# A change to a kernel

A Trainium2 kernel in raw Bass. Each change is traced through the code before it is run; then its result is given, and at the end why.

## The inputs

From the reference program:

~~~python
D_MODEL = 1024
BATCH = 1
SEQ = 128
DEPTH = 2
DEC_BATCH = 1
DEC_SEQ = 1024
PAST_LEN = 128
GRID_W = 64
EPS = 1e-6
D_A = 512
SHORT_K = 3
EMB_DIM = 33
FILT_ORDER = 64
DECAY_TARGET = 1e-2
FAST_DECAY_PCT = 0.3
SLOW_DECAY_PCT = 1.5
MIN_DECAY = math.log(DECAY_TARGET) / SLOW_DECAY_PCT
MAX_DECAY = math.log(DECAY_TARGET) / FAST_DECAY_PCT
N_HEADS_B = 8
Q_RANK = 256
KV_RANK = 256
NOPE_DIM = 64
ROPE_DIM = 32
V_DIM = 64
ROPE_BASE = 10000.0
D_B = N_HEADS_B * V_DIM
QK_DIM = NOPE_DIM + ROPE_DIM
ATTN_SCALE = 1.0 / math.sqrt(QK_DIM)
Q_BLOCK = 128
D_C = 1024
N_GROUPS_C = 8
G_C = D_C // N_GROUPS_C
N_EVEN = (DEPTH + 1) // 2
N_ODD = DEPTH // 2
IN_E = 4 * D_A + Q_RANK + KV_RANK + ROPE_DIM + D_B
SPLIT_E = [3 * D_A, 4 * D_A, 4 * D_A + Q_RANK, 4 * D_A + Q_RANK + KV_RANK, 4 * D_A + Q_RANK + KV_RANK + ROPE_DIM]
kernel_name = 'hybrid_hyena_mla_fnet_prefix_step'
~~~

The reference program's inputs, by name, type and shape:

~~~text
x_prompt: float32 [1, 128, 1024]
x_sample: float32 [1, 1024, 1024]
c: float32 [1, 1024]
cache_ckv: float32 [1, 1, 128, 256]
cache_krope: float32 [1, 1, 128, 32]
c_ctx: float32 [1024]
norm_g: float32 [2, 1024]
w_mod: float32 [2, 1024, 3072]
b_mod: float32 [2, 3072]
w_in_e: float32 [1, 1024, 3104]
conv_w: float32 [1, 3, 1536]
conv_b: float32 [1, 1536]
filt_w1: float32 [1, 33, 64]
filt_b1: float32 [1, 64]
filt_w2: float32 [1, 64, 64]
filt_b2: float32 [1, 64]
filt_w3: float32 [1, 64, 1024]
hyena_skip: float32 [1, 512]
q_norm_g: float32 [1, 256]
kv_norm_g: float32 [1, 256]
w_uq: float32 [1, 256, 768]
w_ukv: float32 [1, 256, 1024]
w_out_e: float32 [1, 1024, 1024]
w_in_o: float32 [1, 1024, 2048]
fnet_w: float32 [1, 8, 128, 128]
w_out_o: float32 [1, 1024, 1024]
final_g: float32 [1024]
~~~

## The kernel

This version passes the check below. Parts that the changes do not touch are left out, as marked.

~~~python
import math
from contextlib import ExitStack
import numpy as np
import concourse.bass as bass
from concourse import mybir
F32 = mybir.dt.float32
F32R = mybir.dt.float32r
ALU = mybir.AluOpType
ACT = mybir.ActivationFunctionType
P = 128
D = 1024
KT = D // P
LS, LP = 1024, 128
TOK = LS + LP
NT = TOK // P
PROMPT = NT - 1
# ... lines 17 to 20 left out
CA = DA // P
# ... lines 22 to 24 left out
HEADS, NOPE, ROPE, VD, RANK = 8, 64, 32, 64, 256
QK = NOPE + ROPE
SCALE = 1.0 / math.sqrt(QK)
PAST = 128
KEYS = PAST + LS
ALLKEYS = KEYS + LP
KS3 = KEYS // 3
# ... lines 32 to 38 left out
STEP_BANK = [{"q0": 3, "q1": 6, "q2": 7, "k0": 1, "k1": 0, "k2": 2, "k3": 3}, {"q0": 3, "q1": 4, "q2": 5, "k0": 1, "k1": 0, "k2": 2, "k3": 3}]
OUT_BANK = [5, 2, 5, 2, 5, 2, 5, 5, 4]
R_BMOD, R_NG, R_CW, R_CB, R_SKIP, R_ALL = 0, 48, 64, 100, 112, 116
# ... lines 42 to 45 left out
def build(nc, T):
    ctx = ExitStack()
    with ctx:
        place = [0]
        def sb(name, width, also_rounded=False):
            base = (nc.sbuf_base + 63) // 64 * 64 + 4 * place[0]
            place[0] += (width + 7) // 8 * 8
            plain = nc.alloc_sbuf_tensor_at(name, [P, width], F32, offset=base)
            return (plain, nc.alloc_sbuf_tensor_at(name + "_r", [P, width], F32R, offset=base)) if also_rounded else plain
        def sem(name):
            return ctx.enter_context(nc.semaphore(name))
        def sems(name, n):
            return [sem(f"{name}{i}") for i in range(n)]
        def split(ap, a):
            return ap.rearrange("p (a b) -> p a b", a=a)
        H, H_r = sb("H", 18432, True)
        H2 = 9216
        SCR, SCR_r = sb("SCR", 9600, True)
        WR, WR_r = sb("WR", 5120, True)
        KV, KV_r = sb("KV", 12544, True)
        WX, WX_r = sb("WX", 1024, True)
        KR_, VR = KV[:, 0:7424], KV[:, 7424:12544]
        bank = ctx.enter_context(nc.psum_tensor("bank", [P, 8, 512], F32))
# ... lines 69 to 82 left out
        rope_q = sb("rope_q", LS)
        kro = split(sb("kro", 10 * ROPE)[:, :], 10)
        krs = split(sb("krs", 8 * ROPE)[:, :], 8)
        krr = split(sb("krr", 10 * ROPE)[:, :], 10)
        fw1 = sb("fw1", FO)
        fw2 = sb("fw2", FO)
        fb = sb("fb", 2)
        fw3 = sb("fw3", 2 * DA)
        tp = split(sb("tp", 2 * P)[:, :], 2)
        tpi = split(sb("tpi", 2 * P)[:, :], 2)
        ssq = sb("ssq", 3 * NT)
        rstd = sb("rstd", 3 * NT)
        ssq2 = sb("ssq2", 2 * NT)
        rstd2 = sb("rstd2", 2 * NT)
# ... lines 97 to 104 stand in the diff
        mod_rows2 = LATS[0:2, 0:6 * P]
        hT = [split(H_r[:, a:a + KT * TOK], KT) for a in (0, H2)]
        h_tmp = [KR_[:, 512 * i:512 * (i + 1)] for i in range(4)]
        w_lat_raw = split(VR[:, 0:KT * LAT], KT)
        w_lat = [split(WR_r[:, 768:5120], KT), split(KV_r[:, 7424:7424 + KT * LAT], KT)]
        sd = H[:, 0:NT * 2 * DA].rearrange("p (t s n) -> p t s n", t=NT, s=2)
        zz = H[:, H2:H2 + NK * 4 * DA].rearrange("p (k q n) -> p k q n", k=NK, q=4)
        yT = split(H[:, 0:KT * TOK], KT)
        y1T = split(SCR[:, 0:KT * TOK], KT)
        wo_raw = [split(H[:, a:a + KT * D], KT) for a in (H2, 0)]
        wo_hi = [[KV_r[:, D * k:D * (k + 1)] for k in range(KT)], [H_r[:, D * k:D * (k + 1)] for k in range(KT, 2 * KT)]]
        wo_lo = [[SCR_r[:, 4096 + D * k:4096 + D * (k + 1)] for k in range(5)] + [WX_r[:, :], WR_r[:, 0:D], WR_r[:, D:2 * D]],
                 [H_r[:, D * k:D * (k + 1)] for k in range(KT)]]
        y_in = [yT, y1T]
# ... lines 119 to 122 left out
        u1 = SCR[:, 0:TOK]
        vt = SCR[:, TOK:2 * TOK]
        x0 = SCR[:, 2 * TOK:3 * TOK]
        ga = SCR[:, 3 * TOK:4 * TOK]
        gb = SCR[:, 4 * TOK:5 * TOK]
        f_z = KR_[:, 4864:4864 + TOK]
        f_x = KR_[:, 6144:6144 + TOK]
        f_r = KR_[:, 0:TOK]
        f_h = [split(SCR[:, 1024 * i:1024 * (i + 1)], 2) for i in range(2)]
        f_mag = [split(SCR[:, 2048 + 1024 * i:3072 + 1024 * i], 2) for i in range(2)]
        norm_rows = WX[0:1, 0:2 * DA]
        ks = split(SCR[:, 0:2048], 4)
        vs = split(SCR[:, 2048:4096], 4)
        kp = split(SCR[:, 4096:6144], 4)
        vp = split(SCR[:, 6144:8192], 4)
# ... lines 138 to 147 stand in the diff
        o_raw = [split(WR[:, 1024 * i:1024 * (i + 1)], KT) for i in (0, 2)]
        o_lo = [split(WR_r[:, 1024 * i:1024 * (i + 1)], KT) for i in (0, 2)]
        o_hi = [split(WR_r[:, 1024 * i:1024 * (i + 1)], KT) for i in (1, 3)]
        decay = [WR[:, 2048 + DA * t:2048 + DA * (t + 1)] for t in range(6)] + [VR[:, 4608:5120], SCR[:, 8832:8832 + DA], WX[:, 0:DA]]
        tf = [WR[:, 2048 * i:2048 * (i + 1)].rearrange("p (q n k) -> p q n k", q=4, n=NK) for i in range(2)]
# ... lines 153 to 165 stand in the diff
        vtm = split(VR[:, 0:NT * DA], NT)
        vall = split(VR[:, :], 10)
        uT = VR[:, 0:TOK]
        sg = VR[:, TOK:2 * TOK]
        ab = split(VR[:, 2304:4608], NT)
        xo = split(KV[:, 0:NT * D], NT)
        fgb = KV[:, 9216:10240]
# ... lines 173 to 178 stand in the diff
        yt = KR_[:, 5676:6828]
        cg = SCR[:, 9216:9472]
        tlp = split(KR_[:, 7084:7340], 2)
        consts_made = sem("consts_made")
        vec_in, small_in, wlat_in, ckc_in = sem("vec_in"), sem("small_in"), sem("wlat_in"), sem("ckc_in")
# ... lines 184 to 191 left out
        kr_rot, kr_T, kr_cp = sem("kr_rot"), sem("kr_T"), sem("kr_cp")
# ... lines 193 to 199 left out
        dec_in, fh_mm, fh_made, fh_zero, sd_made = (sem(n) for n in ("dec_in", "fh_mm", "fh_made", "fh_zero", "sd_made"))
        nrm_mm, nrm_made, nrm_cp, nrm_T, sd_diff, z_in = (sem(n) for n in ("nrm_mm", "nrm_made", "nrm_cp", "nrm_T", "sd_diff", "z_in"))
        tf_in = sems("tf_in", 2)
        k_mm, k_cp, v_mm, v_cp, kp_made, z_made = (sem(n) for n in ("k_mm", "k_cp", "v_mm", "v_cp", "kp_made", "z_made"))
        fh_mag = sem("fh_mag")
        ti_in, vx_in, i_mm, i_done = sems("ti_in", 2), sems("vx_in", 2), sem("i_mm"), sem("i_done")
        wv_in, wq_in, v_all_mm, v_all_cp = sem("wv_in"), sems("wq_in", 2), sem("v_all_mm"), sem("v_all_cp")
# ... lines 207 to 213 stand in the diff
        y_his, y_los = sem("y_his"), sem("y_los")
        uw_his, uw_los, gw_his, gw_los = sem("uw_his"), sem("uw_los"), sem("gw_his"), sem("gw_los")
        g_mm, g_add = sem("g_mm"), sem("g_add")
        tl_in = sem("tl_in")
# ... lines 218 to 223 left out
        dve_done, pool_done = sem("dve_done"), sem("pool_done")
        block = ctx.enter_context(nc.Block())
        class Chain:
            def __init__(self, eng, s):
                self.eng, self.s, self.n, self.i, self.per, self.k = eng, s, 0, None, 0, 0
            def loop(self, i, per):
                self.i, self.per, self.k = i, per, 0
# ... lines 231 to 243 left out
        def _(sp):
            sp.dma_start(vec_rows[0:R_ALL, :], T["vecs"]).then_inc(vec_in, 16)
            sp.dma_start(cond_rows[0:16, :], T["cond"]).then_inc(vec_in, 16)
            for d, src in ((fw1[0:EMB, :], T["f_w1"]), (fw2[0:FO, :], T["f_w2"]), (fb[0:FO, :], T["f_b"]), (f_z[0:EMB, :], T["zT"])):
                sp.dma_start(d, src).then_inc(z_in, 16)
            for i in range(3):
                sp.dma_start(wm[i], T["w_mod"][i]).then_inc(wm_in[i], 16)
            for t in range(NT):
                src = T["x_prompt"] if t == PROMPT else T["x_sample"][t * P:(t + 1) * P, :]
                sp.dma_start(xs[:, t, :], src).then_inc(x_in[t], 16)
# ... lines 254 to 273 left out
            def w_load(j, ahead, used, c):
                src = T["w_in"][j, ahead:CA][bass.ds(c, 1)].rearrange("a p k n -> p a k n")
                sp.wait_ge(d_mm, c * 5 + (used + 1))
                sp.dma_start(w_raw[j % 3].unsqueeze(1), src).then_inc(wr_in[j], 16)
            def m_load(m, ahead, c):
                src = T["w_mod2"][ahead:CA, m][bass.ds(c, 1)].rearrange("a p k n -> p a k n")
                sp.wait_ge(wm_used, c * 3 + (6 + m + 3 * ahead))
                sp.dma_start(wm2.unsqueeze(1), src).then_inc(wm_in[0], 16)
# ... lines 282 to 297 left out
            for a, b in ((0, 6), (6, 7), (7, 8)):
                sp.dma_start(decay[a] if b == a + 1 else WR[:, 2048:5120], T["decay"][:, a:b, :].rearrange("p t n -> p (t n)")).then_inc(dec_in, 16)
# ... lines 300 to 302 left out
            sp.dma_start(tf[0], T["tf"][0]).then_inc(tf_in[0], 16)
            sp.dma_start(w_v, T["w_v"]).then_inc(wv_in, 16)
            sp.wait_ge(fh_made, 4)
            sp.dma_start(tf[1], T["tf"][1]).then_inc(tf_in[1], 16)
# ... lines 307 to 312 stand in the diff
            sp.wait_ge(z_made, NK + 1)
            for s in (2, 3):
                sp.dma_start(ti[s], T["ti"][:, s]).then_inc(ti_in[1], 16)
            for m in (sp_v, sp_x, sp_g):
                sp.wait_ge(m, 16 * (CA + 1))
            for c in range(2):
                sp.dma_start(vf_in[c], T["sp_v"][c]).then_inc(vx_in[c], 16)
                sp.dma_start(xg_in[c], T["sp_x"][c]).then_inc(vx_in[c], 16)
            for c in range(2, CA):
                sp.wait_ge(i_done, c - 1)
# ... lines 323 to 331 stand in the diff
            with sp.Fori(1, HEADS // 2) as i:
                for s in range(2):
                    sp.wait_ge(pj_mm, i * 14 + (7 * s - 7))
                    sp.dma_start(w_q[s].unsqueeze(1), T["w_q"][bass.ds(i * 2 + s, 1)].rearrange("a p k n -> p a k n")).then_inc(wq_in[s], 16)
                    sp.dma_start(w_k[s].unsqueeze(1), T["w_k"][bass.ds(i * 2 + s, 1)].rearrange("a p k n -> p a k n")).then_inc(wq_in[s], 16)
                sp.wait_ge(o_cp, i * 18 + 1)
                sp.dma_start(sgate.unsqueeze(1), T["sp_g"][bass.ds(i, 1)].rearrange("a p n -> p a n")).then_inc(sg_in, 16)
            sp.wait_ge(o_cp, NT * HEADS + 1)
            def x_load(t):
                src = T["x_prompt"] if t == PROMPT else T["x_sample"][t * P:(t + 1) * P, :]
                sp.dma_start(xr[t % 4], src).then_inc(x_in[t], 16)
# ... lines 343 to 357 left out
            with sp.Fori(1, GROUPS) as i:
                for j in range(2):
                    sp.wait_ge((u_mm, gt_mm)[j], i)
                    sp.dma_start(o_raw[j].unsqueeze(1), T["w_io"][j, bass.ds(i, 1)].rearrange("a p k n -> p a k n")).then_inc(ow_in[j], 16)
                    if j == 0:
                        sp.wait_ge(csw_mm, i)
                        sp.dma_start(fw.unsqueeze(1), T["fnet_w"][bass.ds(i, 1)].rearrange("a p n -> p a n")).then_inc(fw_in, 16)
# ... lines 365 to 371 left out
            for t in range(NT):
                sp.wait_ge(out_ready, t + 1)
                dst = T["y_prompt"] if t == PROMPT else T["y_sample"][t * P:(t + 1) * P, :]
                sp.dma_start(dst, xo[:, t, :]).then_inc(st_out, 16)
# ... lines 376 to 378 left out
        def _(pe):
            def product(out, pairs):
                for n, (l, r) in enumerate(pairs):
                    last = nc.tensor.matmul(out, l, r, start=(n == 0), stop=(n == len(pairs) - 1))
                return last
            def product3(out, pairs):
                return product(out, [(l[a], r[b]) for l, r in pairs for a, b in ((0, 0), (0, 1), (1, 0))])
            pe.wait_ge(consts_made, 3)
# ... lines 387 to 396 left out
            for n in range(6):
# ... lines 398 to 403 left out
                product(bank[0:2, n % 3, :], [(cond[:, k, :], wm[n % 3][:, k, :]) for k in range(KT)]).then_inc(wm_used, 1)
# ... lines 405 to 452 left out
            with pe.Fori(0, CA) as c:
                for j in range(5):
# ... lines 455 to 465 left out
                    if j in (0, 1, 3):
# ... lines 467 to 475 left out
                        product(bank[0:2, 7, 0:2 * P], [(cond[:, k, :], wm2[:, k, :]) for k in range(KT)]).then_inc(wm_used, 1)
# ... lines 477 to 480 left out
                    if j == 2:
# ... lines 482 to 489 left out
                        nc.tensor.transpose(bank[:, 6, 0:P], vt[:, LS:TOK], ident[:, :]).then_inc(v_T6, 1)
# ... lines 491 to 503 left out
            for t in range(NT):
                if t >= 3:
                    pe.wait_ge(fh_made, t - 2)
# ... lines 507 to 512 left out
            pe.wait_ge(fh_made, NT)
            pe.wait_ge(sd_made, NT)
            pe.wait_ge(sd_diff, NT)
            for kt in range(NK):
                s = kt % 2
                pe.wait_ge(tf_in[s], 16 * (kt // 2 + 1))
                if kt:
                    pe.wait_ge(k_cp, kt)
# ... lines 521 to 523 left out
                if kt:
                    pe.wait_ge(v_cp, kt)
# ... lines 526 to 540 left out
            def inverse(c, kts):
                b0 = (4, 0)[c % 2]
# ... lines 543 to 547 left out
                if kts[-1] == NK - 1:
                    product(bank[:, b0 + 2, 0:P], [(yp[:, q, c * P:(c + 1) * P], tpi[:, q, :]) for q in range(2)]).then_inc(i_mm, 1)
# ... lines 550 to 559 left out
            for c in range(2, CA):
                pe.wait_ge(i_done, c - 1)
                inverse(c, range(NK))
            pe.wait_ge(i_done, CA - 1)
            pe.wait_ge(wv_in, 16)
            def gate_row(l, n, b):
                pe.wait_ge(dg_made, 4 * l + n + 1)
                nc.tensor.matmul(bank[:, b, :], ones[:, :], diag[l][n % 2], start=True, stop=True).then_inc(dg_mm, 1)
            for t in range(10):
                if t >= 2:
                    pe.wait_ge(v_all_cp, t - 1)
                product(bank[:, 6 + t % 2, :], [(keysT[:, k, t * P:(t + 1) * P], w_v[:, k, :]) for k in range(2)]).then_inc(v_all_mm, 1)
                if t % 2 and t < 8:
# ... lines 573 to 579 stand in the diff
                for s in range(2):
                    def project(s, *steps):
                        for name in steps:
                            if name == STEPS[s][0]:
                                pe.wait_ge(wq_in[s], i * 32 + 32)
                            if name == "q2" and s:
                                pe.wait_ge(o_cp, i * 18 + 8)
                            if name == "k2" and s:
                                pe.wait_ge(o_cp, i * 18 + 7)
                            if name == "k3":
                                pe.wait_ge(pj_q, i * 6 + (3 * s + 1))
                            n = int(name[1])
                            wt, src, m = (w_q[s], cqT, P) if name[0] == "q" else (w_k[s], keysT, NOPE)
                            a, w = KS3 * n, KS3 if n < 3 else P
                            product(bank[0:m, STEP_BANK[s][name], 0:w], [(wt[:, k, 0:m], src[:, k, a:a + w]) for k in range(2)]).then_inc(pj_mm, 1)
                    def scores(t):
                        if t >= 2:
# ... lines 597 to 616 stand in the diff
                                last = nc.tensor.transpose(bank[:, 3 * (t % 2) + n - 7, KS3:KS3 + P], px[t % 2][:, n * P:(n + 1) * P], ident[:, :])
                            last.then_inc(pt_mm_d, 1)
                        if t == 0:
                            pe.wait_ge(pj_q, i * 6 + (3 * s + 3))
                        for n in range(7 if t < PROMPT else 1):
                            last = nc.tensor.transpose(bank[:, 6 + n // 4, n % 4 * P:(n % 4 + 1) * P], px[t % 2][:, n * P:(n + 1) * P], ident[:, :])
                        last.then_inc(pt_mm_a, 1)
                    def outputs(s, t):
                        u = 9 * s + t
                        pe.wait_ge(pt_cp_a, i * 18 + (u + 2))
                        if t == 7:
                            pe.wait_ge(o_cp, i * 18 + (u + 1))
                            if s == 0:
                                pe.wait_ge(pj_q, i * 6 + 6)
# ... lines 631 to 643 stand in the diff
                        project(0, "q1", "q2", "k3")
                    else:
                        outputs(0, PROMPT - 1)
                        outputs(0, PROMPT)
                    pe.wait_ge(pj_k, i * 8 + (4 * s + 4))
                    scores(1)
                    probs_T(0)
                    for t in range(1, NT):
# ... lines 652 to 659 left out
                        if t == 1 and s == 0:
                            pe.wait_ge(v_pair, i + 1)
# ... lines 662 to 667 left out
            pe.wait_ge(o_cp, NT * HEADS + 1)
# ... lines 669 to 694 left out
            def fourier(g, first=False, final=False):
# ... lines 696 to 752 left out
                product(bank[:, 7, 0:P], [(ab[:, PROMPT, q * P:(q + 1) * P], tlp[:, q, :]) for q in range(2)]).then_inc(y_mm, 1)
# ... lines 754 to 760 left out
        def _(act):
# ... lines 762 to 768 left out
            def layer_input():
                for e in range(24):
# ... lines 771 to 777 left out
                    nc.scalar.activation(tmp, bank[:, 1 + e % 6, 0:w], ACT.Identity, scale=gsc[:, k, grp:grp + 1],
                                         bias=modc[:, k, grp:grp + 1]).then_inc(h_full, 1)
# ... lines 780 to 782 left out
            def next_input(t):
# ... lines 784 to 786 left out
                for k in range(KT):
                    last = nc.scalar.activation(xr[t % 4][:, k * P:(k + 1) * P], bank[:, 6 - 2 * (t % 2) + k // 4, k % 4 * P:(k % 4 + 1) * P], ACT.Identity,
                                                scale=gsc[:, 8 + k, grp:grp + 1], bias=modc[:, 24 + k, grp:grp + 1])
# ... lines 790 to 827 left out
            nc.scalar.copy(w_lat[0], w_lat_raw).then_inc(wl_hi, 1)
            for n in range(6):
                act.wait_ge(wm_used, n + 1)
                nc.scalar.copy(mod_rows[:, n * 512:(n + 1) * 512], bank[0:2, n % 3, :]).then_inc(mr_cp, 1)
            act.wait_ge(mod_made, 2)
            layer_input()
            def w_split_hi(j, c, used):
# ... lines 835 to 837 left out
                nc.scalar.copy(w_hi[j % 3], w_raw[j % 3]).then_inc(w_his, 1)
            act.wait_ge(l_T, 1)
            nc.scalar.copy(keysT[:, :, 0:P], split(bank[:, 6, 0:2 * P], 2)).then_inc(l_cp, 1)
            for t in range(NT + 1):
                if t < NT:
# ... lines 843 to 845 left out
                    for j in range(2):
                        last = nc.scalar.activation(junk_l[j], bank[:, 2 * (t % 2) + j, 0:RANK], ACT.Square,
                                                    accum_out=ssq2[:, 2 * t + j:2 * t + j + 1])
                    last.then_inc(l_sq, 1)
                if t:
                    act.wait_ge(l_T, t + 1)
                    src = bank[:, 4 + (t - 1) % 2, :].rearrange("p (a k n) -> p a k n", a=2, k=2)
                    nc.scalar.copy(cqT[:, :, (t - 1) * P:t * P], src[:, 0])
                    nc.scalar.copy(keysT[:, :, t * P:(t + 1) * P], src[:, 1]).then_inc(l_cp, 1)
# ... lines 855 to 857 left out
            nc.scalar.copy(kT[1][64:96, :], bank[0:ROPE, 0:3, :].rearrange("p a n -> p (a n)")[:, 0:ALLKEYS]).then_inc(kr_cp, 1)
            def spill(c, ready, n, buf, dst, s):
                act.wait_ge(ready, c + n)
                act.dma_start(T[dst][bass.ds(c, 1)].rearrange("a p n -> p a n"), buf.unsqueeze(1)).then_inc(s, 16)
# ... lines 862 to 864 left out
            def mod_row(c, m):
                act.wait_ge(wm_used, c * 3 + (7 + m))
                nc.scalar.copy(mod_rows2[:, 2 * P * m:2 * P * (m + 1)], bank[0:2, 7, 0:2 * P]).then_inc(mr_cp, 1)
            def hyena_input(c, last):
                for j, (dst, m0) in enumerate(((u1, 4), (vt, 8), (x0, 0))):
# ... lines 870 to 880 left out
                    nc.scalar.activation(split(dst, 3), bank[:, 3 * (j % 2):3 * (j % 2) + 3, 0:T3], ACT.Identity, scale=col[:, bass.ds(c + (R_CW + 12 + m0), 1)],
                                         bias=col[:, bass.ds(c + (R_CB + m0), 1)]).then_inc(d_mid, 1)
                    if j < 2:
                        mod_row(c, j)
                for odd in range(2):
                    act.wait_ge((v_T6, v_T7)[odd], c * (2 - odd) + 1)
                    nc.scalar.copy(vtm[:, NK * odd:NK * (odd + 1), bass.ds(c * P, P)], split(bank[:, 6 + odd, :], NK)).then_inc((v_rel6, v_rel7)[odd], 1)
                act.wait_ge(v_T6, c * 2 + 2)
                nc.scalar.copy(vtm[:, PROMPT, bass.ds(c * P, P)], bank[:, 6, 0:P]).then_inc(v_rel6, 1)
# ... lines 890 to 904 left out
            for t in range(NT):
                act.wait_ge(fh_made, t + 1)
# ... lines 907 to 910 left out
            act.wait_ge(fh_made, NT)
            nc.scalar.copy(split(norm_rows, 2), bank[0:1, 6:8, :]).then_inc(nrm_cp, 1)
            for kt in range(NK):
                act.wait_ge(k_mm, kt + 1)
                if kt:
                    act.wait_ge(z_made, kt)
# ... lines 917 to 919 left out
                nc.scalar.copy(ks, bank[:, 0:4, :]).then_inc(k_cp, 1)
                act.wait_ge(v_mm, kt + 1)
                nc.scalar.copy(vs, bank[:, 4:8, :]).then_inc(v_cp, 1)
            act.wait_ge(k_mm, NK + 1)
            act.wait_ge(z_made, NK)
            nc.scalar.copy(ks[:, 0:2, :], bank[:, 0:2, :])
            nc.scalar.copy(vs[:, 0:2, :], bank[:, 2:4, :]).then_inc(k_cp, 1)
# ... lines 927 to 947 stand in the diff
                    for t in range(NT):
                        u = 9 * s + t
                        if t == 0:
                            act.wait_ge(pt_mm_d, i * 16 + (8 * s + 1))
                            act.wait_ge(o_mm, i * 18 + (9 * s + 1))
                            nc.scalar.copy(pT[0][:, 7:9, :], bank[:, 0:2, KS3:KS3 + P]).then_inc(pt_cp_d, 1)
                            exps(1)
                        act.wait_ge(pt_mm_a, i * 18 + (u + 1))
                        act.wait_ge(o_mm, i * 18 + (u if t >= 2 else 9 * s + 1))
                        if t < PROMPT:
                            nc.scalar.copy(pT[t % 2][:, 0:7, :].rearrange("p a n -> p (a n)"), banks(6, 2, 0, 7 * P)).then_inc(pt_cp_a, 1)
                            if t:
# ... lines 960 to 968 stand in the diff
            o_split_hi(0, 0)
            def fourier(g, first=False, last=False):
                act.wait_ge(csw_mm, g + 1)
                nc.scalar.copy(csw[:, :], bank[:, 7, 0:256]).then_inc(csw_cp, 1)
# ... lines 973 to 975 left out
                nc.scalar.copy(split(uT, 3), bank[:, 0:3, 0:T3]).then_inc(u_cp, 1)
# ... lines 977 to 981 left out
                for n in (1, 3):
                    act.wait_ge(ab_mm, g * 5 + (n + 1))
                    nc.scalar.copy(ab[:, 2 * n:2 * n + 2, :], split(bank[:, 7, :], 2)).then_inc(ab_o, 1)
# ... lines 985 to 990 left out
                nc.scalar.copy(cd[:, 1, :], bank[:, 6, 0:FQ]).then_inc(cd_cp, 1)
# ... lines 992 to 997 left out
        def _(dve):
            link = Chain(dve, dve_done)
            tscal, stt, tt_ = nc.vector.tensor_scalar, nc.vector.scalar_tensor_tensor, nc.vector.tensor_tensor
# ... lines 1001 to 1009 left out
            def gains(l):
                stt(gsc[:, 8 * l:8 * l + 8, :], modc[:, 24 * l + 8:24 * l + 16, :], 1.0,
                    col[:, R_NG + 8 * l:R_NG + 8 * l + 8].unsqueeze(2).broadcast_to([P, KT, 2]), ALU.add, ALU.mult).then_inc(mod_made, 1)
            dve.wait_ge(z_in, 64)
            for n in range(2):
# ... lines 1015 to 1020 left out
                tscal(f_x[0:FO, :], f_x[0:FO, :], PI_IN, -PI_IN, ALU.min, ALU.max).then_inc(f_red, 1)
            def normalise(l, dst, src):
                for t in range(NT):
                    dve.wait_ge(x_rs, NT * l + t + 1)
                    tscal(dst[:, t, :], src[:, t, :], rstd[:, NT * l + t:NT * l + t + 1], None, ALU.mult).then_inc(x_n, 1)
            def layer_input():
                for e in range(24):
# ... lines 1028 to 1035 left out
                    tt_(hT[1][:, k, a:a + w], tmp, hT[0][:, k, a:a + w].bitcast(F32), ALU.subtract).then_inc(h_lo, 1)
            dve.wait_ge(wl_hi, 1)
            tt_(w_lat[1], w_lat_raw, w_lat[0].bitcast(F32), ALU.subtract).then_inc(wl_lo, 1)
# ... lines 1039 to 1064 left out
            def w_split_lo(j, c):
                dve.wait_ge(w_his, c * 5 + (j + 1))
                tt_(w_lo[j % 3], w_raw[j % 3], w_hi[j % 3].bitcast(F32), ALU.subtract).then_inc(w_los, 1)
# ... lines 1068 to 1078 left out
            def hyena_input(c, final):
                link.loop(c, 3)
                for j, (dst, m0) in enumerate(((u1, 4), (vt, 8), (x0, 0))):
# ... lines 1082 to 1084 left out
                    tap(dst, 3 * (j % 2), col[:, bass.ds(c + (R_CW + 24 + m0), 1)], True).then_inc(d_rel[j], 1)
                    if j == 1:
                        dve.wait_ge(d_rel[1], c + 1)
                        tt_(vt, vt, u1, ALU.mult).then_inc(v_ready, 1)
# ... lines 1089 to 1091 left out
                tt_(x0, x0, ga, ALU.mult).then_inc(xg_ready, 1)
# ... lines 1093 to 1095 left out
                tt_(modc[:, bass.ds(c * 6 + 24, 6), :], split(bank[:, 7, 0:12], 6),
                    col[:, bass.ds(c * 6 + (R_BMOD + 24), 6)].unsqueeze(2).broadcast_to([P, 6, 2]), ALU.add).then_inc(mod_made, 1)
# ... lines 1098 to 1106 left out
            for t in range(NT):
# ... lines 1108 to 1113 left out
                tt_(f, bank[:, b:b + 2, :], decay[t].unsqueeze(1).broadcast_to([P, 2, DA]), ALU.mult).then_inc(fh_made, 1)
                dve.wait_ge(fh_made, t + 1)
# ... lines 1116 to 1119 left out
                tt_(sd[:, t, 1, :], f[:, 0, :], f[:, 1, :], ALU.subtract).then_inc(sd_diff, 1)
            dve.wait_ge(nrm_T, 1)
            nc.vector.reciprocal(rnorm[:, :], bank[:, 7, 0:2 * CA]).then_inc(nrm_made, 1)
            for kt in range(NK):
                dve.wait_ge(v_cp, kt + 1)
                tt_(vp[:, 0:2, :], vs[:, 0:2, :], vs[:, 2:4, :], ALU.add)
                link(tt_(vp[:, 2:4, :], vs[:, 0:2, :], vs[:, 2:4, :], ALU.subtract))
                dve.wait_ge(kp_made, kt + 1)
# ... lines 1128 to 1133 left out
                tt_(zz[:, kt, 2:4, :], kp[:, 0::2, :], kp[:, 1::2, :], ALU.subtract).then_inc(z_made, 1)
# ... lines 1135 to 1140 left out
            for c in range(CA):
# ... lines 1142 to 1148 left out
                link(stt(vf[:, LS:TOK], bank[:, 4 - 4 * s + 2, 0:P], rnorm[:, CA + c:CA + c + 1], vf[:, LS:TOK], ALU.mult, ALU.add))
                tt_(yT[:, c, :], vf, xg_in[s], ALU.mult).then_inc(i_done, 1)
            def gate_diag(l, n):
                if n >= 2:
                    dve.wait_ge(dg_mm, 4 * l + n - 1)
                for a in range(4):
                    last = tscal(diag[l][n % 2][:, a * P:(a + 1) * P], ident[:, :], modc[:, 24 * l + 16 + 4 * (n % 2) + a, n // 2:n // 2 + 1], None, ALU.mult)
# ... lines 1156 to 1159 left out
                        dve.wait_ge(dg_mm, 4 * l + n - 1)
                        nc.vector.tensor_copy(gateb[:, (n - 2) // 2, n % 2 * 512:(n % 2 + 1) * 512], bank[:, b[n - 2], :]).then_inc(gb_cp, 1)
                    if n < 4:
                        gate_diag(l, n)
# ... lines 1164 to 1173 stand in the diff
                        dve.wait_ge(pj_mm, i * 14 + (7 * s + 1 + STEPS[s].index(name)))
                        b, a = STEP_BANK[s][name], KS3 * n
                        w = min(KS3, LS - a)
                        if n:
                            dve.wait_ge(pj_q, i * 6 + (3 * s + n))
                        nc.vector.tensor_copy(qT[s][0:NOPE, a:a + KS3], bank[0:NOPE, b, 0:KS3])
                        if w < KS3:
                            nc.vector.tensor_copy(qT[s][64:96, a + w:a + KS3], bank[64:96, b, w:KS3])
# ... lines 1182 to 1230 stand in the diff
            link.end(HEADS // 2)
            def wo_split_lo(l, h, ks):
                a = slice(512 * h, 512 * (h + 1))
                for k in ks:
                    dve.wait_ge(wo_his, 16 * l + 8 * h + k + 1)
                    tt_(wo_lo[l][k][:, a], wo_raw[l][:, k, a], wo_hi[l][k][:, a].bitcast(F32), ALU.subtract).then_inc(wo_los, 1)
            def out_los(l):
                def y_lo(t):
# ... lines 1239 to 1242 left out
                    tt_(lo, y_in[l][:, :, t * P:(t + 1) * P], hi.bitcast(F32), ALU.subtract).then_inc(y_los, 1)
# ... lines 1244 to 1247 left out
                for t in range(NT):
# ... lines 1249 to 1258 left out
                    if l == 0:
# ... lines 1260 to 1265 left out
                        tscal(x, x, rstd[:, NT + t:NT + t + 1], None, ALU.mult).then_inc(x_n, 1)
            def next_lo(t):
                dve.wait_ge(h_hi, 12 + t + 1)
                a = slice(t * P, (t + 1) * P)
                tt_(hT[1][:, :, a], split(xr[t % 4], KT), hT[0][:, :, a].bitcast(F32), ALU.subtract).then_inc(h_lo, 1)
            def o_split_lo(j, g):
                dve.wait_ge((uw_his, gw_his)[j], g + 1)
                tt_(o_lo[j], o_raw[j], o_hi[j].bitcast(F32), ALU.subtract).then_inc((uw_los, gw_los)[j], 1)
            out_los(0)
            o_split_lo(0, 0)
            def fourier(g, first=False, final=False):
# ... lines 1277 to 1296 left out
                tt_(y1T[:, bass.ds(g, 1), LS:TOK].rearrange("p a n -> p (a n)"), bank[:, 7, 0:P], sg[:, LS:TOK], ALU.mult).then_inc(y_rel, 1)
# ... lines 1298 to 1302 left out
                tt_(y1T[:, bass.ds(g, 1), 0:LS].rearrange("p a n -> p (a n)"), yt[:, 0:LS], sg[:, 0:LS], ALU.mult).then_inc(y_done, 1)
# ... lines 1304 to 1307 left out
            link.end(GROUPS)
            out_los(1)
            dve.wait_ge(fg_in, 16)
            for t in range(NT):
                dve.wait_ge(x_rs, 2 * NT + t + 1)
                stt(xo[:, t, :], xo[:, t, :], rstd[:, 2 * NT + t:2 * NT + t + 1], fgb, ALU.mult, ALU.mult).then_inc(out_ready, 1)
        @block.gpsimd
        def _(pool):
            link = Chain(pool, pool_done)
            link(nc.gpsimd.memset(ident[:, :], 0.0))
            nc.gpsimd.affine_select(out=ident[:, :], in_=ident[:, :], compare_op=ALU.not_equal, fill=1.0, base=0,
# ... lines 1319 to 1325 stand in the diff
            def row_norms(l):
                for t in range(NT):
                    a = NT * l + t
                    pool.wait_ge(x_sq, a + 1)
# ... lines 1330 to 1334 left out
            for t in range(NT):
                pool.wait_ge(fh_made, t + 1)
                if t in (0, PROMPT):
                    pool.wait_ge(fh_zero, 1 + t // PROMPT)
                nc.gpsimd.tensor_tensor(sd[:, t, 0, :], f_h[t % 2][:, 0, :], f_h[t % 2][:, 1, :], ALU.add).then_inc(sd_made, 1)
            pool.wait_ge(sp_g, 16 * (CA + 1))
            for kt in range(NK):
                pool.wait_ge(k_cp, kt + 1)
# ... lines 1343 to 1349 stand in the diff
            row_norms(2)
def tables():
    f = np.float32
    out = {}
# ... lines 1354 to 1361 left out
    zs, ds = positions(LS)
# ... lines 1363 to 1428 left out
def kernel(**inputs):
# ... lines 1430 to 1433 left out
    T = {n: nc.dram_tensor(f"{n}_in", a.shape, F32, kind="ExternalInput").ap() for n, a in arrays.items()}
    for n, shape in OUTS.items():
        T[n] = nc.dram_tensor(f"{n}_out", shape, F32, kind="ExternalOutput").ap()
    for n in SPILLS:
        T[n] = nc.dram_tensor(f"{n}_rows", (CA, P, TOK), F32, kind="Internal").ap()
    T["sp_1"] = nc.dram_tensor("sp_1_rows", (NT, P, D), F32, kind="Internal").ap()
# ... lines 1440 to 1443 left out
~~~

## The check

Each version is built for the chip and then run in the instruction-level simulator with its race detector on. The run must end, and the outputs must be finite and agree with the reference within bounds. A version can fail by a data race, a semaphore race, a deadlock, NaN or inf, wrong values, a read of memory that it has not written, or a refusal by the build. The simulator fills memory that was never written with NaN and refuses most reads of bytes that still belong to an earlier tile.

## Change 1, to the kernel above

~~~diff
--- before.py
+++ after.py
@@ -97,8 +97,6 @@
         rnorm = sb("rnorm", 2 * CA)
         amax = sb("amax", 2)
         nmax = sb("nmax", 2)
-        rsum = sb("rsum", 2)
-        rinv = sb("rinv", 2)
         wm = [split(H[:, 4096 * i:4096 * (i + 1)], KT) for i in range(3)]
         mod_rows = KR_[64:66, 0:3 * D]
         wm2 = split(WR[:, 2048:4096], KT)
@@ -138,10 +136,23 @@
         yp = split(WX[:, 0:1024], 2)
         ti = [split(m, 4) for m in (WR[:, 0:2048], WR[:, 2048:4096], SCR[:, 0:2048], SCR[:, 2048:4096])]
         qT = [SCR[:, TOK * i:TOK * (i + 1)] for i in range(2)]
+        q_lo = [SCR_r[:, TOK * i:TOK * (i + 1)] for i in range(2)]
+        def q_hi(s, a, b):
+            if s == 0:
+                return [(WR_r[:, a:b], a, b)]
+            out = []
+            if a < LS:
+                e = min(b, LS)
+                out.append((WX_r[:, a:e], a, e))
+            if b > LS:
+                out.append((WR_r[:, 4864:4864 + b - LS], LS, b))
+            return out
         px = [SCR[:, TOK * (2 + i):TOK * (3 + i)] for i in range(2)]
         pT = [split(SCR[:, TOK * (4 + i):TOK * (5 + i)], NT) for i in range(2)]
         sgate = SCR[:, TOK * 6:TOK * 7]
-        vpair = split(SCR[:, TOK * 7:TOK * 7 + 10 * P], 10)
+        v_st = [[SCR[:, TOK * 7 + P * k:TOK * 7 + P * (k + 1)] for k in range(10)],
+                [H[:, 17408 + P * k:17408 + P * (k + 1)] for k in range(8)] + [SCR[:, 9344 + P * k:9344 + P * (k + 1)] for k in range(2)]]
+        v_st_parts = [(0, split(SCR[:, TOK * 7:TOK * 7 + 10 * P], 10), 0, 10), (1, split(H[:, 17408:18432], 8), 0, 8), (1, split(SCR[:, 9344:9600], 2), 8, 10)]
         w_raw = [split(SCR[:, 5 * TOK + 1024 * i:5 * TOK + 1024 * (i + 1)], KT) for i in range(3)]
         w_lo = [split(SCR_r[:, 5 * TOK + 1024 * i:5 * TOK + 1024 * (i + 1)], KT) for i in range(3)]
         w_hi = [split(m, KT) for m in (WX_r[:, :], WR_r[:, 0:1024], WR_r[:, 1024:2048])]
@@ -153,13 +164,15 @@
         vf_in = [SCR[:, 4096 + TOK * i:4096 + TOK * (i + 1)] for i in range(2)]
         xg_in = [SCR[:, 4096 + TOK * (2 + i):4096 + TOK * (3 + i)] for i in range(2)]
         w_v = split(H[:, 17408:18432], 2)
-        w_q = [split(WR[:, 1024 + 256 * i:1280 + 256 * i], 2) for i in range(2)]
-        w_k = [split(WR[:, 1536 + 128 * i:1664 + 128 * i], 2) for i in range(2)]
-        rtmp = WR[:, 1792:2176]
+        w_q = [split(WR[:, 4096 + 256 * i:4352 + 256 * i], 2) for i in range(2)]
+        w_k = [split(WR[:, 4608 + 128 * i:4736 + 128 * i], 2) for i in range(2)]
+        rtmp = WR[:, 3712:4096]
+        rec = WR[:, 4992:5120]
+        k_hi = [WR_r[:, TOK + 1280 * i:TOK + 1280 * (i + 1)] for i in range(2)]
         fw = WR[:, 4096:4224]
         csw = WR[:, 4224:4480]
         gateb = split(LATS[:, :], 2)
-        diag = [[WR[:, 4608:5120], m] for m in (WR[:, 4096:4608], VR[:, 4608:5120])]
+        diag = [[SCR[:, 4608:5120], SCR[:, 5120:5632]], [WR[:, 4608:5120], VR[:, 4608:5120]]]
         junk = [H[:, 16384 + 1024 * i:16384 + 1024 * (i + 1)] for i in range(2)]
         junk_l = [SCR[:, 256 * i:256 * (i + 1)] for i in range(2)]
         ckc = VR[:, 4352:4608]
@@ -173,6 +186,7 @@
         cqT = split(KR_[:, 0:2304], 2)
         keysT = split(KR_[:, 2304:4864], 2)
         kT = [KR_[:, 4864 + 1280 * i:6144 + 1280 * i] for i in range(2)]
+        k_lo = [KV_r[:, 4864 + 1280 * i:6144 + 1280 * i] for i in range(2)]
         tl = KR_[:, 0:16 * FQ].rearrange("p (n q k) -> p n q k", n=NK, q=4)
         cd = split(KR_[:, 4128:4644], 2)
         tt = split(KR_[:, 4644:5676], 4)
@@ -207,7 +221,8 @@
         dg_made, dg_mm, gb_cp = sem("dg_made"), sem("dg_mm"), sem("gb_cp")
         pj_mm, pj_q, pj_k = sem("pj_mm"), sem("pj_q"), sem("pj_k")
         v_pair, pads_made = sem("v_pair"), sem("pads_made")
-        s_mm, s_max, s_exp, p_norm = sem("s_mm"), sem("s_max"), sem("s_exp"), sem("p_norm")
+        kr_los, pk_his, pq_his, pq_los = (sem(n) for n in ("kr_los", "pk_his", "pq_his", "pq_los"))
+        s_mm, s_max, s_exp = sem("s_mm"), sem("s_max"), sem("s_exp")
         pt_mm_a, pt_mm_d, pt_cp_a, pt_cp_d = sem("pt_mm_a"), sem("pt_mm_d"), sem("pt_cp_a"), sem("pt_cp_d")
         o_mm, o_cp, sg_in = sem("o_mm"), sem("o_cp"), sem("sg_in")
         wo_in, wo_his, wo_los = sems("wo_in", 2), sem("wo_his"), sem("wo_los")
@@ -307,6 +322,10 @@
             for s in range(2):
                 sp.wait_ge(v_mm, s + 1)
                 sp.dma_start(tf[s], T["tf"][2 + s]).then_inc(tf_in[s], 16)
+            sp.wait_ge(fh_made, NT)
+            for s in range(2):
+                sp.dma_start(w_q[s], T["w_q"][s]).then_inc(wq_in[s], 16)
+                sp.dma_start(w_k[s], T["w_k"][s]).then_inc(wq_in[s], 16)
             for s in range(2):
                 sp.wait_ge(v_mm, NK - 1 + s)
                 sp.dma_start(ti[s], T["ti"][:, s]).then_inc(ti_in[0], 16)
@@ -323,9 +342,6 @@
                 sp.dma_start(vf_in[c % 2], T["sp_v"][c]).then_inc(vx_in[c % 2], 16)
                 sp.dma_start(xg_in[c % 2], T["sp_x"][c]).then_inc(vx_in[c % 2], 16)
             sp.wait_ge(i_done, CA)
-            for s in range(2):
-                sp.dma_start(w_q[s], T["w_q"][s]).then_inc(wq_in[s], 16)
-                sp.dma_start(w_k[s], T["w_k"][s]).then_inc(wq_in[s], 16)
             sp.dma_start(sgate, T["sp_g"][0]).then_inc(sg_in, 16)
             for h in range(2):
                 sp.dma_start(wo_raw[0][:, :, 512 * h:512 * (h + 1)], T["w_oe"][:, :, 512 * h:512 * (h + 1)]).then_inc(wo_in[h], 16)
@@ -573,7 +589,7 @@
                     gate_row(0, t // 2, t // 2)
             pe.wait_ge(v_all_cp, 10)
             pe.wait_ge(gb_cp, 4)
-            pe.wait_ge(pads_made, 1)
+            pe.wait_ge(kr_los, 4)
             for m in (pt_cp_a, o_cp, o_mm):
                 pe.sem_inc(m, 1)
             with pe.Fori(0, HEADS // 2) as i:
@@ -597,20 +613,24 @@
                             pe.wait_ge(s_exp, i * 18 + (9 * s + t - 1))
                             pe.wait_ge(pt_cp_d, i * 16 + (8 * s + t - 1))
                         b0 = 3 * (t % 2)
-                        q = qT[s][:, t * P:(t + 1) * P]
+                        if t % 3 == 0:
+                            pe.wait_ge(pq_los, i * 6 + (3 * s + t // 3 + 1))
+                        a = slice(t * P, (t + 1) * P)
+                        q = (q_hi(s, a.start, a.stop)[0][0], q_lo[s][:, a])
+                        k = (k_hi[s], k_lo[s])
                         if t < PROMPT:
                             for n in range(3):
                                 if n == 1 and t == 1:
                                     pe.wait_ge(o_cp, i * 18 + (9 * s + 1))
                                 if n == 2 and t > 2:
                                     pe.wait_ge(o_cp, i * 18 + (9 * s + t - 1))
-                                last = nc.tensor.matmul(bank[:, b0 + n, 0:KS3], q, kT[s][:, n * KS3:(n + 1) * KS3], start=True, stop=True)
+                                last = product3(bank[:, b0 + n, 0:KS3], [(q, [m[:, n * KS3:(n + 1) * KS3] for m in k])])
                         else:
-                            last = nc.tensor.matmul(bank[:, b0, 0:P], q, kT[s][:, KEYS:ALLKEYS], start=True, stop=True)
+                            last = product3(bank[:, b0, 0:P], [(q, [m[:, KEYS:ALLKEYS] for m in k])])
                         last.then_inc(s_mm, 1)
                     def probs_T(t):
                         u = 9 * s + t
-                        pe.wait_ge(p_norm, i * 18 + (u + 1))
+                        pe.wait_ge(s_exp, i * 18 + (u + 1))
                         pe.wait_ge(pt_cp_a, i * 18 + (u + 1))
                         if t < PROMPT:
                             for n in range(7, 9):
@@ -631,13 +651,12 @@
                         o = bank[:, OUT_BANK[t], KS3:KS3 + P]
                         if t < PROMPT:
                             pe.wait_ge(pt_cp_d, i * 16 + (8 * s + t + 1))
-                            last = product(o, [(vpair[:, kt, :], pT[t % 2][:, kt, :]) for kt in range(9)])
+                            last = product(o, [(v_st[s][kt], pT[t % 2][:, kt, :]) for kt in range(9)])
                         else:
-                            last = product(o, [(vpair[:, 9, :], pT[t % 2][:, 0, :])])
+                            last = product(o, [(v_st[s][9], pT[t % 2][:, 0, :])])
                         last.then_inc(o_mm, 1)
                     if s == 0:
                         project(0, "q0", "k0", "k1", "k2")
-                    pe.wait_ge(pj_q, i * 6 + (3 * s + 1))
                     pe.wait_ge(pj_k, i * 8 + (4 * s + 3))
                     scores(0)
                     if s == 0:
@@ -927,21 +946,37 @@
             for t in range(10):
                 act.wait_ge(v_all_mm, t + 1)
                 nc.scalar.copy(vall[:, t, :], bank[:, 6 + t % 2, :]).then_inc(v_all_cp, 1)
+            act.wait_ge(consts_made, 5)
+            act.wait_ge(i_done, CA)
+            for m in range(2):
+                nc.scalar.copy(k_hi[m][64:P, :], kT[m][64:P, :]).then_inc(kr_cp, 1)
+            act.wait_ge(pads_made, 1)
+            for h in range(2):
+                for m, a, b in q_hi(h, 0, TOK):
+                    last = nc.scalar.copy(m[QK:P], qT[h][QK:P, a:b])
+                last.then_inc(kr_cp, 1)
             with act.Fori(0, HEADS // 2) as i:
                 def keys(s, *parts):
                     for n in parts:
                         name = f"k{n}"
                         act.wait_ge(pj_mm, i * 14 + (7 * s + 1 + STEPS[s].index(name)))
                         a, w = KS3 * n, KS3 if n < 3 else P
-                        nc.scalar.copy(kT[s][0:NOPE, a:a + w], bank[0:NOPE, STEP_BANK[s][name], 0:w]).then_inc(pj_k, 1)
-                keys(0, 0, 1, 2)
+                        nc.scalar.copy(k_hi[s][0:NOPE, a:a + w], bank[0:NOPE, STEP_BANK[s][name], 0:w]).then_inc(pk_his, 1)
+                def query_his(s, *parts):
+                    for n in parts:
+                        act.wait_ge(pj_q, i * 6 + (3 * s + n + 1))
+                        for m, a, b in q_hi(s, KS3 * n, KS3 * (n + 1)):
+                            last = nc.scalar.copy(m[0:QK], qT[s][0:QK, a:b])
+                        last.then_inc(pq_his, 1)
+                keys(0, 0)
+                query_his(0, 0)
+                keys(0, 1, 2)
                 for s in range(2):
                     def exps(t):
                         act.wait_ge(s_max, i * 18 + (9 * s + t + 1))
                         b0 = 3 * (t % 2)
                         src, dst = (bank[:, b0:b0 + 3, 0:KS3], split(px[t % 2], 3)) if t < PROMPT else (bank[:, b0, 0:P], px[t % 2][:, 0:P])
-                        nc.scalar.activation(dst, src, ACT.Exp, scale=SCALE, bias=nmax[:, t % 2:t % 2 + 1],
-                                             accum_out=rsum[:, t % 2:t % 2 + 1]).then_inc(s_exp, 1)
+                        nc.scalar.activation(dst, src, ACT.Exp, scale=SCALE, bias=nmax[:, t % 2:t % 2 + 1]).then_inc(s_exp, 1)
                     exps(0)
                     if s == 0:
                         keys(0, 3)
@@ -960,9 +995,12 @@
                                 exps(t + 1)
                         else:
                             nc.scalar.copy(pT[t % 2][:, 0, :], bank[:, 6, 0:P]).then_inc(pt_cp_a, 1)
+                        if t == 0:
+                            query_his(s, 1, 2)
                         if s == 0 and t == PROMPT - 1:
                             keys(1, 0)
                     if s == 0:
+                        query_his(1, 0)
                         keys(1, 1, 2, 3)
             act.wait_ge(o_cp, NT * HEADS + 1)
             out_his(0)
@@ -1164,10 +1202,23 @@
             dve.wait_ge(i_done, CA)
             dve.wait_ge(st_state, 32)
             gate_rows(0, range(4))
+            for m in range(2):
+                dve.wait_ge(kr_cp, m + 2)
+                tt_(k_lo[m][64:P, :], kT[m][64:P, :], k_hi[m][64:P, :].bitcast(F32), ALU.subtract).then_inc(kr_los, 1)
+            for h in range(2):
+                dve.wait_ge(kr_cp, h + 4)
+                for m, a, b in q_hi(h, 0, TOK):
+                    last = tt_(q_lo[h][QK:P, a:b], qT[h][QK:P, a:b], m[QK:P].bitcast(F32), ALU.subtract)
+                last.then_inc(kr_los, 1)
             dve.wait_ge(v_all_cp, 10)
+            for s, m, a, b in v_st_parts:
+                last = nc.vector.memset(m[:, :, (1 - s) * VD:(2 - s) * VD], 1.0)
+            link(last)
             with dve.Fori(0, HEADS // 2) as i:
-                link.loop(i, 2 * (3 + 2 * NT))
-                nc.vector.tensor_copy(vpair, vall[:, :, bass.ds(i * P, P)]).then_inc(v_pair, 1)
+                link.loop(i, 2 * (3 + 3 * NT))
+                for s, m, a, b in v_st_parts:
+                    last = nc.vector.tensor_copy(m[:, :, s * VD:(s + 1) * VD], vall[:, a:b, bass.ds(i * P + s * VD, VD)])
+                last.then_inc(v_pair, 1)
                 def queries(s, *parts):
                     for n in parts:
                         name = f"q{n}"
@@ -1182,49 +1233,61 @@
                         tt_(qT[s][64:96, a:a + w], bank[64:96, b, 0:w], rope_q[64:96, a:a + w], ALU.mult)
                         link(tt_(rtmp[64:96, 0:w], bank[96:128, b, 0:w], rope_q[96:128, a:a + w], ALU.mult))
                         tt_(qT[s][64:96, a:a + w], qT[s][64:96, a:a + w], rtmp[64:96, 0:w], ALU.add).then_inc(pj_q, 1)
+                def query_los(s, *parts):
+                    for n in parts:
+                        dve.wait_ge(pq_his, i * 6 + (3 * s + n + 1))
+                        for m, a, b in q_hi(s, KS3 * n, KS3 * (n + 1)):
+                            last = tt_(q_lo[s][0:QK, a:b], qT[s][0:QK, a:b], m[0:QK].bitcast(F32), ALU.subtract)
+                        last.then_inc(pq_los, 1)
+                def key_los(s, *parts):
+                    for n in parts:
+                        dve.wait_ge(pk_his, i * 8 + (4 * s + n + 1))
+                        a, w = KS3 * n, KS3 if n < 3 else P
+                        tt_(k_lo[s][0:NOPE, a:a + w], bank[0:NOPE, STEP_BANK[s][f"k{n}"], 0:w], k_hi[s][0:NOPE, a:a + w].bitcast(F32), ALU.subtract).then_inc(pj_k, 1)
                 queries(0, 0)
+                key_los(0, 0)
+                query_los(0, 0)
+                key_los(0, 1, 2)
                 for s in range(2):
                     def maxima(t):
                         dve.wait_ge(s_mm, i * 18 + (9 * s + t + 1))
+                        if t >= 2 or s:
+                            dve.wait_ge(s_exp, i * 18 + (9 * s + t - 1 if t >= 2 else 9))
                         b0, m = 3 * (t % 2), t % 2
                         src = bank[:, b0:b0 + 3, 0:KS3] if t < PROMPT else bank[:, b0, 0:P]
                         link(nc.vector.tensor_reduce(amax[:, m:m + 1], src, mybir.AxisListType.XY if t < PROMPT else mybir.AxisListType.X, ALU.max))
                         tscal(nmax[:, m:m + 1], amax[:, m:m + 1], -SCALE, None, ALU.mult).then_inc(s_max, 1)
-                    def norm(t):
-                        m, w = t % 2, KEYS if t < PROMPT else P
-                        dve.wait_ge(s_exp, i * 18 + (9 * s + t + 1))
-                        link(nc.vector.reciprocal(rinv[:, m:m + 1], rsum[:, m:m + 1]))
-                        tscal(px[m][:, 0:w], px[m][:, 0:w], rinv[:, m:m + 1], None, ALU.mult).then_inc(p_norm, 1)
                     def outputs(s, t):
                         dve.wait_ge(o_mm, i * 18 + (9 * s + t + 2))
-                        r, a = slice(s * VD, (s + 1) * VD), t * P
-                        tt_(yT[r, bass.ds(i + CA, 1), a:a + P].rearrange("p a n -> p (a n)"), bank[r, OUT_BANK[t], KS3:KS3 + P], sgate[r, a:a + P], ALU.mult).then_inc(o_cp, 1)
+                        r, sums, a = slice(s * VD, (s + 1) * VD), slice((1 - s) * VD, (2 - s) * VD), t * P
+                        o = bank[:, OUT_BANK[t], KS3:KS3 + P]
+                        link(nc.vector.reciprocal(rec[r], o[sums]))
+                        link(tt_(rec[r], rec[r], sgate[r, a:a + P], ALU.mult))
+                        tt_(yT[r, bass.ds(i + CA, 1), a:a + P].rearrange("p a n -> p (a n)"), o[r], rec[r], ALU.mult).then_inc(o_cp, 1)
                     maxima(0)
                     if s == 0:
                         queries(0, 1)
-                        norm(0)
+                        key_los(0, 3)
                         queries(0, 2)
                         dve.wait_ge(sg_in, i * 16 + 16)
                     else:
                         outputs(0, PROMPT - 1)
                         outputs(0, PROMPT)
-                        norm(0)
                     maxima(1)
-                    norm(1)
                     for t in range(1, PROMPT):
                         maxima(t + 1)
                         u = 9 * s + t
                         dve.wait_ge(pt_mm_d, i * 16 + (8 * s + t + 1))
                         dve.wait_ge(o_mm, i * 18 + (u if t >= 2 else 9 * s + 1))
                         nc.vector.tensor_copy(pT[t % 2][:, 7:9, :], bank[:, 3 * (t % 2):3 * (t % 2) + 2, KS3:KS3 + P]).then_inc(pt_cp_d, 1)
-                        if t == PROMPT - 1:
-                            norm(PROMPT)
-                            outputs(s, t - 1)
-                        else:
-                            outputs(s, t - 1)
-                            norm(t + 1)
+                        if t <= 2:
+                            query_los(s, t)
+                        outputs(s, t - 1)
                     if s == 0:
+                        key_los(1, 0)
                         queries(1, 0, 1, 2)
+                        query_los(1, 0)
+                        key_los(1, 1, 2, 3)
                     else:
                         outputs(1, PROMPT - 1)
                         outputs(1, PROMPT)
@@ -1319,7 +1382,10 @@
                                     pattern=[[-1, P]], channel_multiplier=1).then_inc(consts_made, 1)
             nc.gpsimd.memset(ones[:, :], 1.0).then_inc(consts_made, 1)
             nc.gpsimd.memset(half_neg[:, :], -0.5).then_inc(consts_made, 1)
-            pool.wait_ge(consts_made, 3)
+            for n, m in enumerate(kT):
+                pool.wait_ge(consts_made, 3 + n)
+                nc.gpsimd.memset(m[QK:P, :], 0.0).then_inc(consts_made, 1)
+            pool.wait_ge(consts_made, 5)
             def inverse_root(dst, src, n, width):
                 link(nc.gpsimd.tensor_scalar(src, src, 1.0 / n, EPS, ALU.mult, ALU.add))
                 return nc.gpsimd.tensor_tensor(dst, src, half_neg[:, 0:width], ALU.pow)
@@ -1343,7 +1409,7 @@
                 nc.gpsimd.tensor_tensor(kp[:, 0:2, :], ks[:, 0:2, :], ks[:, 2:4, :], ALU.add)
                 nc.gpsimd.tensor_tensor(kp[:, 2:4, :], ks[:, 0:2, :], ks[:, 2:4, :], ALU.subtract).then_inc(kp_made, 1)
             pool.wait_ge(i_done, CA)
-            for m in (qT[0], qT[1], kT[0], kT[1]):
+            for m in qT:
                 link(nc.gpsimd.memset(m[QK:P, :], 0.0))
             pool.sem_inc(pads_made, 1)
             row_norms(1)
~~~

### Trace

1. Hunks in order.
- `rsum`, `rinv` removed.
- New F32R views: `q_lo` (on `qT`), `q_hi(0)` = WR 0:1152, `q_hi(1)` = WX 0:1024 plus WR 4864:4992. `vpair` becomes `v_st`: SCR 8064:9344, H 17408:18432, SCR 9344:9600.
- `w_q` to WR 4096:4608, `w_k` to 4608:4864, `rtmp` to 3712:4096, `rec` 4992:5120, `k_hi` WR 1152:3712.
- `diag[0]` to SCR 4608:5632; `k_lo` on `kT`.
- Semaphores `kr_los`, `pk_his`, `pq_his`, `pq_los` added, `p_norm` removed.
- SP: first `w_q`/`w_k` loads moved earlier, behind `fh_made >= NT`.
- PE: `kr_los >= 4` replaces `pads_made`; `scores` uses `product3` and `pq_los`; `probs_T` waits on `s_exp`; outputs use `v_st`; one `pj_q` wait removed.
- ACT: hi copies of rows 64:128 and q pads; `keys` writes `k_hi`; `query_his`; `accum_out` dropped.
- DVE: lo subtractions, ones memset, per-head V copies, `norm` removed, reciprocal in `outputs`, link count 2·(3+27).
- Pool: `kT` pad memsets moved to kernel start; the late memset keeps `qT` only.

2. The moved `kT` pad memset. `kT[0]` = KV 4864:6144, `kT[1]` = KV 6144:7424, partitions 96:128. Pool writes them after only `consts_made >= 3 + n`. Does it collide with `f_z` (KV 4864:6016) or `f_x` (6144:7296)? The load is `f_z[0:EMB, :]`, partitions 0:33, and the printed `f_x` access is `[0:FO, :]`, 64 partitions if FO is FILT_ORDER. Those partitions are disjoint from 96:128. `h_tmp` (0:2048), `mod_rows` (0:3072), `cqT` and `keysT` (to 4864) lie below. `LATS`, `xs` and others are defined in lines left out, so survival of the zeros until attention is not shown in full; the printed code has no overwriter before ACT copies them into `k_hi`.

3. `consts_made` counts: 3 old increments, then 4 and 5, each behind a wait for the previous value. PE's `>= 3` is still met by the third increment. ACT's `>= 5` orders the memsets before `copy(k_hi[m][64:P], kT[m][64:P])`.

4. Early weight loads into WR 4096:4864. Earlier users: `decay[4]` = 4096:4608 and `decay[5]` = 4608:5120, read by the DVE product that increments `fh_made`; `fh_made >= 9` covers them. `tf` and `ti` in WR end at 4096. `diag[0]` left WR for this reason, and `diag[1][0]`, `fw`, `csw` belong after attention. No overlap remains. `wq_in[s]` still reaches 32 for i=0.

5. `diag[0]` = SCR 4608:5632 overlaps `vf_in[0]` (4096:5248) and `vf_in[1]` (5248:6400). DVE waits `i_done >= CA` before `gate_rows`, and PE's last inverse precedes that count. Later `pT[0]` (4608:5760) is written after PE passed `gb_cp >= 4`, which follows the last `dg_mm`. Ordered both ways.

6. ACT's pre-loop copies write WR 1152:3712 and WR 0:1152, over `ti[0]`, `ti[1]`, and WX over `yp`. `i_done >= CA` follows all inverse matmuls. `kr_cp`: the printed earlier increment is one, so the new ones are 2, 3, 4, 5, matching DVE waits `m + 2` and `h + 4`. Lines 855 to 857 are left out; the count rests on the printed increment. `kr_los` reaches 4.

7. `v_st[1]` overlays `w_v` (H 17408:18432). The ones memset follows `v_all_cp >= 10`, after the last read of `w_v`. But `wo_raw[0]` = H 9216:17408 stops exactly at 17408, so the `w_oe` load is clear. For s=0 the ones go in columns 64:128 and V in 0:64; s=1 is mirrored. So `o[r]` holds head s and `o[sums]` the key sums, per query column. `link(last)` separates memset from copies. The refill at i+1 follows DVE's `outputs(1, PROMPT)` wait on `o_mm`.

8. `reciprocal(rec[r], o[sums])` reads PSUM partitions 64:128 into SBUF 0:64 (reverse for s=1), one PSUM input. The passing rope line shifts 32 partitions likewise; for a 64-partition shift the Trainium skill does not say. `rec[r]` and `sgate[r]` start at the same partition. Links per head: 3 queries, 9 maxima, 18 outputs = 30, agreeing with `2 * (3 + 3 * NT)`. The next `reciprocal` overwrites `rec` after the previous final `tt_` read it on the same queue; a `maxima` link usually lies between, but `outputs(0, 7)`, `outputs(0, 8)` are adjacent with different semaphores. This same-engine write-after-read has no printed wait.

9. The removed `norm` carried `s_exp >= 9s+t+1` and gave `p_norm`. `probs_T` now waits `s_exp` at the same value. `nmax[m]` reuse: `maxima` waits `s_exp >= 9s+t-1` for t >= 2 and `s_exp >= 9` for s=1, t<2; for s=0, t<2, i>0, DVE has seen `o_mm` of the last tile. `px` overwrite by `exps(t+1)` follows ACT's `pt_mm_a` wait for t. Closed.

10. PSUM sharing without `norm`. `exps(t)` on ACT reads banks b0..b0+2, columns 0:384. DVE at t copies `bank[:, 3*(t%2):+2, 384:]` after `pt_mm_d`, which follows `s_exp` for t. DVE `outputs(s, t-1)` reads `OUT_BANK[t-1]`. At t=1: bank 5, while ACT's concurrent `exps(2)` reads banks 0:3 and `exps(1)` (3:6) finished before `pt_mm_d`. At t=2: bank 2, `exps(3)` reads 3:6. At t=6: `OUT_BANK[5]`=2, `exps(7)` 3:6. At t=7: bank 5, `exps(8)` bank 0. No clash.

11. Start of head 0. DVE: `maxima(0)`, `queries(0, 1)` (bank 6), `key_los(0, 3)` (bank 3), `queries(0, 2)` (bank 7). ACT `exps(0)` reads 0:3, `keys(0, 3)` reads bank 3 and signals `pk_his` before DVE reads it. Scores(0) into banks 0:3 wait `pj_k >= 3`, now posted after DVE's read. `k3` into bank 3 waits `pj_q >= 1`. `scores(1)` waits `pj_k >= 4`. Fine.

12. Start of head 1. DVE `maxima(0)` then `outputs(0, 7)` reads bank 5 and `outputs(0, 8)` bank 4; `exps(0)` reads 0:3. `scores(1)` waits `o_cp >= 10` at n=1, but writes bank 3 first, guarded by `pj_k >= 8`. DVE order `key_los(1, 0)`, `queries(1, 0, 1, 2)`: k0 of head 1 sits in bank 1; ACT `keys(1, 0)` comes after t=7. PE's projection order is left out. DVE's `query_los(1, 0)` needs `pq_his` 4 from ACT, which needs `pj_q` 4, already posted. No cycle in printed lines.

13. `query_his(s, 1, 2)` at t=0 needs `pj_q >= 3s+3`, which PE's `probs_T(0)` already required. DVE `query_los(s, 1)` at t=1 and `(s, 2)` at t=2 precede `scores(3)` and `scores(6)`. PE reaches `scores(3)` needing `pq_los` 2; DVE's path there needs `s_mm` 3 and `pt_mm_d` 2; the PE loop is left out, and `scores(3)` already waits `pt_cp_d >= 2`, posted just before. Consistent.

14. In place: `q_lo` overwrites `qT` after `pq_his`. `queries` n=1 writes other columns. Next pair rewrites `qT[0]` and `k_hi[0]` after all head-0 scores. `q_hi(1)` slice at t=8 gives WR 4864:4992, clear of `rec`. Operand pairs start on equal partitions.

15. Weighing. No certain fault appears. The riskiest new access is the early `w_q`/`w_k` load over `decay`, closed by `sp.wait_ge(fh_made, NT)`; next come the `rec` reuse of step 8 and the unseen users of the `kT` pads. The forecast is a pass.

Verdict before the run: it passes the check (chance of passing: 57 in 100).

### Result

The version failed with a data race.

~~~text
RaceCondition: Single-core race (core 0)
WRITE(WR_53) without proper synchronization with prior op READ(WR_53) which is DVE instruction #421, but this WRITE is only synchronized with DVE instructions through #420.
Prior Instruction I-6229 : DVE TensorTensor out=[dt.float32@H_49_set:R[DVE_tmp_6234][[18432, 64], [1, 128]]] in=[dt.float32@bank_set+2944:[[4096, 64], [1, 128]], dt.float32@WR_53_set+4992:[[5120, 64], [1, 128]]] op=AluOpType.mult  update:S[o_cp]++1
Current Instruction I-6237 : DVE Reciprocal wait:S[o_mm]>=R[DVE_tmp_6211] out=[dt.float32@WR_53_set+4992:[[5120, 64], [1, 128]]] in=[dt.float32@bank_set+264576:[[4096, 64], [1, 128]]]  update:S[dve_done]++1
~~~

## Trying a fix

Step 8 found it: DVE #421 (I-6229, bank 5) is the multiply of `outputs(0, 7)` reading `rec`; I-6237 (bank 4) is the `reciprocal` of `outputs(0, 8)`. `outputs(1, 6)`, `(1, 7)`, `(1, 8)` are equally adjacent. One `o_cp` wait inside `outputs` covers every pair.

~~~diff
--- before.py
+++ after.py
@@ -1260,4 +1260,5 @@
                     def outputs(s, t):
                         dve.wait_ge(o_mm, i * 18 + (9 * s + t + 2))
+                        dve.wait_ge(o_cp, i * 18 + (9 * s + t + 1))
                         r, sums, a = slice(s * VD, (s + 1) * VD), slice((1 - s) * VD, (2 - s) * VD), t * P
                         o = bank[:, OUT_BANK[t], KS3:KS3 + P]
~~~

PE raises `o_cp` once before its loop and each `outputs` raises it once, in order, so `9 * s + t + 1` plus `i * 18` counts exactly the multiplies already issued: no deadlock, and `rec` is free before `reciprocal`. Link counts stay at 60. The run stopped inside the start of head 1, so its later tiles, the next pairs and the later users of moved buffers are untested; a hidden fault there is the remaining risk. Chance of passing: 77 in 100.

The patched version passed the check.

The run confirms that the `o_cp` wait removes the race and that no other check fails in the whole run; the patched version was not run on a chip. The patch cures the fault. Where a `link` already lies between two calls the wait is redundant. The try called `outputs(1, 6)`, `outputs(1, 7)` and `outputs(1, 8)` equally adjacent, but the first two were already ordered: PE's `outputs` waits at `t == 7` for `o_cp >= i * 18 + (u + 1)`, which counts the multiply of tile 6, before the matmuls whose `o_mm` the next `reciprocal` waits for. Of these calls only `outputs(1, 7)` and `outputs(1, 8)` lacked the edge. A second `rec` buffer used in turn would be another place to mend, untried.

## Why change 1 failed

The rule comes from the message: DVE queue order does not order a write after a read, so a wait or an explicit drain must cover the reader. The earlier kernel made the same adjacent calls, but its `outputs` had no shared scratch to overwrite.

Harm on a chip is unsettled. The Trainium skill, "VectorE: DVE Perf Modes", reports stale data measured for a same-engine read-after-write, which is the other direction. Its hold model, unbacked by vendor documents, would hold this `reciprocal` because its PSUM start quadrant changes; the message grants no such hold.

The trace in hindsight. Step 8 reached the exact pair and stopped. It neither closed the suspicion nor followed it to a failure. Step 15 then said "No certain fault appears" and ranked `rec` below an access that a printed wait closes. The unchecked assumption was that DVE queue order covers a write after a read.

The printed code showed the gap. The reader posts `o_cp`, while the next `reciprocal` waits on `o_mm` alone, and the `o_cp` wait in PE's `outputs` stands under `if t == 7`, so it orders tile 6 before tile 7 but not tile 7 before tile 8. The edge is missing whatever the timing, so it belonged first.

Step 8 also missed the same pattern in `outputs(1, 7)` and `outputs(1, 8)`; no run tested that pair alone. Step 12 visited the head-0 pair again but checked only banks. Step 9 misplaced one wait: `exps(1)` is issued before ACT's `pt_mm_a` wait for t = 0. It overwrites `px[1]`, last read by the transposes of tile 7 of the previous head, and ACT's `pt_mm_a` wait for that tile already closes this. The early `w_q` load and the `kT` pads stand unchanged in the patched version.

To carry over. When a change gives a repeatedly called DVE helper a single scratch buffer, list every place where two calls are adjacent and find the wait that puts the next call's first write after the previous call's last read. If neither such a wait, directly or through another engine, nor an explicit drain between the calls exists, forecast a race.
